# A change to a kernel

A Trainium2 kernel in raw Bass. Each change is traced through the code before it is run; then its result is given, and at the end why.

## The inputs

From the reference program:

~~~python
D_MODEL = 1024
BATCH = 1
SEQ = 256
DEPTH = 1
D_MIX = D_MODEL
D_CONV = D_MIX // 2
CONV_GROUPS = 8
CONV_GROUP_DIM = D_CONV // CONV_GROUPS
CONV_WIDTH = 3
GDN_HEADS = 4
GDN_HEAD_DIM = (D_MIX - D_CONV) // GDN_HEADS
GDN_WIDTH = GDN_HEADS * GDN_HEAD_DIM
GDN_CONV_WIDTH = 4
GDN_CHUNK = 64
D_FF = 2816
NORM_EPS = 1e-6
D_IN_PROJ = 3 * D_CONV + 4 * GDN_WIDTH + 2 * GDN_HEADS
CONV_DIM = 1024
CONV_KERNEL = 31
N_HEADS = 8
QK_NOPE_DIM = 128
QK_ROPE_DIM = 64
V_HEAD_DIM = 128
Q_LORA_RANK = 384
KV_LORA_RANK = 256
ROPE_THETA = 10000.0
Q_BLOCK = 128
D_FF_2 = 4 * D_MODEL
N_BRANCHES = 2
EPS = 1e-6
IN_WIDTHS = (2 * CONV_DIM, Q_LORA_RANK, KV_LORA_RANK, QK_ROPE_DIM, N_BRANCHES * D_MODEL)
IN_DIM = sum(IN_WIDTHS)
IN_SPLIT = tuple(int(v) for v in np.cumsum(IN_WIDTHS)[:-1])
_drawn_inputs = setup_inputs
def setup_inputs(seed=0):
    out = dict(first_inputs(seed))
    for name, value in second_inputs(seed + 1).items():
        if name != "x":
            out[name + "_2"] = value
    return out
def setup_inputs(seed=0):
    import zlib
    import numpy as np
    out = dict(_drawn_inputs(seed))
    spreads = {}
    factors = {'gdn_A_log': 3.783,
     'gdn_dt_bias': 8.0,
     'gdn_out_norm': 3.848,
     'ffn2_norm': 3.378,
     'b_ada_2': 3.886,
     'g_pre_mix_2': 7.503,
     'g_post_mix_2': 8.0,
     'g_pre_mlp_2': 8.0,
     'g_post_mlp_2': 8.0,
     'conv_b_2': 52.902,
     'conv_norm_g_2': 7.974,
     'conv_norm_b_2': 64.0,
     'q_norm_g_2': 8.0,
     'kv_norm_g_2': 8.0}
    for name, (base, spread) in spreads.items():
        noise = np.random.default_rng([zlib.crc32(name.encode()), seed]).standard_normal(out[name].shape)
        drawn = base * np.exp(spread * noise) if base else spread * noise
        out[name] = __import__('jax').numpy.asarray(drawn.astype(out[name].dtype))
    for name, factor in factors.items():
        out[name] = (out[name] * factor).astype(out[name].dtype)
    return out
~~~

## The kernel

This version passes the check below. Parts that the changes do not touch are left out, as marked.

~~~python
from contextlib import ExitStack
import math
import numpy as np
import concourse.bass as bass
from concourse import mybir
F32 = mybir.dt.float32
F32R = mybir.dt.float32r
BF16 = mybir.dt.bfloat16
I32 = mybir.dt.int32
ACT = mybir.ActivationFunctionType
ALU = mybir.AluOpType
AX_X = mybir.AxisListType.X
P = 128
T = 256
D = 1024
KT = D // P
EPS = 1e-6
D_FF = 2816
FF_STEPS = D_FF // 256
D_CONV = 512
HEADS = 4
DH = 128
CH = 128
UNITS = HEADS * (T // CH)
LEVELS = 7
MIX_COLS = 3592
TAPS = 31
PAD = TAPS - 1
NH = 8
NOPE = 128
ROPE = 64
Q_LAT = 384
KV_LAT = 256
D_MLP = 4096
# ... lines 35 to 42 stand in the diff
SLOTS = 3
SLAB = 2048
ADA_TILES = 6 * KT
ADA_STEPS = ADA_TILES // 2
ADA_MLP = 4
ADA_EARLY = ADA_STEPS - ADA_MLP
_at = 0
C = {}
for _name, _width in (("ident", P), ("ones", P), ("eps", 1), ("eps_sq", 1), ("inv_freq", 1), ("qk_scale", 1), ("swap", P),
                      ("causal", 3 * P), ("upper", P), ("levels", LEVELS * P), ("row_of", 64), ("grp_row_of", 32),
                      ("row_pick", 8), ("grp_sel", 4 * P), ("restart", T)):
    C[_name] = _at
    _at += _width
N_CONST = _at
N_CONST_FIRST = C["swap"]
N_CONST_BOTH = C["upper"]
CON_FLOATS = max(N_CONST, N_CONST_BOTH + KT * T + 2 * T)
VECS = {}
_rows = [0, 0, 0, 0, 0]
for _g, _name, _n in ((4, "ffn1_norm", 8), (4, "c_2", 8), (0, "mix_norm", 8), (0, "conv_out_norm", 4), (0, "gdn_out_norm", 1),
                      (0, "ffn2_norm", 8), (0, "final_norm", 8), (0, "conv_short_w", 12), (0, "gdn_conv_w", 48),
                      (1, "g_pre_mix_2", 8), (1, "g_post_mix_2", 8), (1, "g_pre_mlp_2", 8), (1, "g_post_mlp_2", 8),
                      (1, "conv_b_2", 8), (1, "conv_norm_g_2", 8), (1, "conv_norm_b_2", 8), (1, "q_norm_g_2", 3),
                      (1, "kv_norm_g_2", 2), (1, "b_ada_2", 48)):
    VECS[_name] = (_g, _rows[_g])
    _rows[_g] += _n
_rows[2] = _rows[3] = 124
STAGE_ROWS = tuple(_rows)
def constants():
# ... lines 72 to 76 left out
    put("ones", np.ones((P, P)))
# ... lines 78 to 109 left out
    restart = np.ones((8, T))
# ... lines 111 to 116 left out
    qk = np.ones((8, 1))
# ... lines 118 to 123 left out
        plan.extend([(name + "_gate", 0), (name + "_up", 0)])
        for k in range(1, FF_STEPS):
            plan.extend([(name + "_gate", k), (name + "_up", k), (name + "_down", k - 1)])
        plan.append((name + "_down", FF_STEPS - 1))
    ffn("ffn1")
    plan.extend([("mix", n) for n in range(15)])
    plan.extend([("mix_out", n) for n in range(4)])
    ffn("ffn2")
    plan.extend([("glu", n) for n in range(8)] + [("lat", n) for n in range(3)])
    plan.extend([("gate_b", 0), ("gate_b", 1), ("gate_b", 2)])
    plan.extend([("uq", n) for n in range(3)] + [("ukv", n) for n in range(2)])
    plan.extend([("gate_b", 3)] + [("gate_a", n) for n in range(4)])
    for phase in ("attn_out", "conv_out", "w_out"):
        plan.extend([(phase, n) for n in range(4)])
    plan.append(("mlp_in", 0))
    for k in range(1, MLP_STEPS):
        plan.extend([("mlp_in", k), ("mlp_out", k - 1)])
    plan.append(("mlp_out", MLP_STEPS - 1))
    return plan
SEQUENCES = {
    "x_high": (("n1_xh", 8), ("n2_xh", 8), ("mo_xh", 4), ("n3_xh", 8), ("h_xh", 8), ("c_xh", 8), ("h2_xh", 8)),
    "x_low": (("n1_xl", 8), ("n2_xl", 8), ("mo_xl", 4), ("n3_xl", 8), ("h_xl", 8), ("c_xl", 8), ("h2_xl", 8)),
    "y_high": (("lat_yh", 5), ("o_yh", 8), ("w_yh", 4)),
    "y_low": (("lat_yl", 5), ("o_yl", 8), ("w_yl", 4)),
    "head_parts": (("mask", 2), ("q", 6), ("k", 4), ("v", 4)),
    "squares": (("n1_sq", 2), ("n2_sq", 4), ("n3_sq", 4), ("f_sq", 4)),
# ... lines 150 to 156 stand in the diff
    "row_banks": (("gate_row", 2), ("z_bank", 4)),
    "row_reads": (("gate_kept", 2), ("z_sq", 4)),
    "row_steps": (("mo_half", 1), ("g_add", 3), ("gate_ready", 1), ("z_total", 2)),
    "roots": (("n1_std", 1), ("n2_std", 1), ("qk_std", 1), ("short_std", 1), ("o_std", 1), ("n3_std", 1),
              ("g_std", 1), ("lat_std", 2), ("ln_std", 1), ("f_std", 1), ("y_std", 1), ("x3_std", 1), ("z_std", 2)),
    "inverses": (("n1_rstd", 1), ("n2_rstd", 1), ("qk_rstd", 1), ("short_rstd", 1), ("o_rstd", 1), ("n3_rstd", 1),
                 ("g_rstd", 1), ("ln_rstd", 1), ("f_rstd", 1), ("y_rstd", 1), ("z_rstd", 2)),
    "resid_ready": (("x_in", 4), ("ffn1_resid", 4), ("mix_resid", 4), ("ffn2_resid", 4), ("x3", 4)),
    "hidden_gate": (("ffn1_gate", FF_STEPS), ("ffn2_gate", FF_STEPS), ("mlp_relu", MLP_STEPS)),
    "hidden_up": (("ffn1_up", FF_STEPS), ("ffn2_up", FF_STEPS)),
    "hidden_silu": (("ffn1_silu", FF_STEPS), ("ffn2_silu", FF_STEPS)),
    "hidden": (("ffn1_h", FF_STEPS), ("ffn2_h", FF_STEPS), ("mlp_sq", MLP_STEPS)),
    "hidden_high": (("ffn1_fh", FF_STEPS), ("ffn2_fh", FF_STEPS), ("mlp_fh", MLP_STEPS)),
    "hidden_low": (("ffn1_fl", FF_STEPS), ("ffn2_fl", FF_STEPS), ("mlp_fl", MLP_STEPS)),
}
SHARED = {}
for _sem, _stages in SEQUENCES.items():
    _n = 0
    for _stage, _count in _stages:
        SHARED[_stage] = (_sem, _n)
        _n += _count
PLAN = slab_plan()
SLAB_OF = {entry: s for s, entry in enumerate(PLAN)}
FIRST = {}
for _s, (_phase, _step) in enumerate(PLAN):
    FIRST.setdefault(_phase, _s)
# ... lines 183 to 210 left out
    def sync(self):
        self.engine.wait_ge(self.semaphore, self.n)
def slab_floats(s):
# ... lines 214 to 218 left out
    return SLAB
def two_blocks(nc, a):
    with ExitStack() as ctx:
# ... lines 222 to 226 left out
        raw = sb("raw", [P, SLOTS, SLAB])
        wh = sb("wh", [P, SLOTS, SLAB], F32R)
        wl = sb("wl", [P, SLOTS, SLAB], F32R)
        resid = sb("resid", [P, KT, T])
        xh = sb("xh", [P, KT, T], F32R)
        xl = sb("xl", [P, KT, T], F32R)
        vec = sb("vec", [P, 4 * P + STAGE_ROWS[4]])
        ada_raw = sb("ada_raw", [P, KT, 256])
        ada_sum = sb("ada_sum", [P, 256])
        ada = sb("ada", [P, ADA_TILES])
        mods = sb("mods", [P, 4, KT])
        c_act = sb("c_act", [P, KT])
        rstd = sb("rstd", [P, T])
        std = sb("std", [P, T])
        zero = sb("zero", [1, 512], BF16)
        fh = sb("fh", [P, 2, T], F32R)
        fl = sb("fl", [P, 2, T], F32R)
        hid = sb("hid", [P, 4, 2 * T])
        a_log = sb("a_log", [4, 2])
        g_cum = sb("g_cum", [4, T])
        beta_row = sb("beta_row", [4, T])
        att_col = sb("att_col", [P, 16])
        with ExitStack() as first:
            work1 = sb("work1", [P, 17600], where=first)
        yh = sb("yh", [P, KT, T], F32R)
        yl = sb("yl", [P, KT, T], F32R)
        work2 = sb("work2", [P, 13552])
        def tiles(ap, n):
            return ap.rearrange("p (n t) -> p n t", n=n)
        pt_mem = ada_raw[:, :, :].rearrange("p k m -> p (k m)")
# ... lines 257 to 262 stand in the diff
        ident, ones = const("ident", P), const("ones", P)
        eps, eps_sq = const("eps", 1), const("eps_sq", 1)
        def col(name, t, rows=P):
            g, r = VECS[name]
            return vec[0:rows, g * P + r + t:g * P + r + t + 1]
        def tap(k, t):
            r = k * KT + t
            return vec[:, (2 + r // 124) * P + r % 124:(2 + r // 124) * P + r % 124 + 1]
        def turned_input(t):
            return ps[t // 2][:, (t % 2) * T:(t % 2 + 1) * T]
        def pair(ap):
            return ap.rearrange("p (m t) -> p m t", m=2)
        def spread(ap, n):
            return ap.unsqueeze(1).to_broadcast([ap.shape[0], n, ap.shape[1]])
        used = {"w1": 0, "w2": 0}
        def w1(n):
            used["w1"] += n
            return work1[:, used["w1"] - n:used["w1"]]
        def w2(n):
            used["w2"] += n
            return work2[:, used["w2"] - n:used["w2"]]
        QW = T + 3
        w_qkvp = w1(12 * QW)
        qkvp = tiles(w_qkvp, 12)
        t_mat, tt_mat, x_mat = (w_qkvp[:, n * 1024:(n + 1) * 1024] for n in range(3))
        qkv = tiles(w1(12 * T), 12)
        w_sq = w1(2048)
# ... lines 290 to 317 left out
        conv = tiles(w2(2048), KT)
# ... lines 319 to 360 left out
        def S(name):
            name = SHARED.get(name, (name, 0))[0]
            if name not in named:
                named[name] = sem("s_" + name)
            return named[name]
        def at(name, count):
            return S(name), count + SHARED.get(name, (name, 0))[1]
        slot_loaded = [sem(f"slot{i}_loaded") for i in range(SLOTS)]
        high_done = sem("high_done")
        low_done = sem("low_done")
# ... lines 371 to 381 left out
        def _(sp):
            def slot(s, k):
                n = SLAB if k != 3 else 1536
                return raw[:, s % SLOTS, 0:n].rearrange("p (k m) -> p k m", k=k)
            def free(s):
                if not isinstance(s, int) or s >= SLOTS:
                    sp.wait_ge(low_done, s - SLOTS + 1)
# ... lines 389 to 455 left out
            for n, c0 in enumerate(MIX_COL):
# ... lines 457 to 472 left out
            for s in range(FIRST["glu"], FIRST["mlp_in"]):
# ... lines 474 to 486 left out
                elif phase == "uq":
                    free(s)
                    for k in range(3):
# ... lines 490 to 492 left out
                        else:
                            dst, src = dst.rearrange("p (h c) -> p h c", h=NH), uq[:, k, :, NOPE:NOPE + ROPE]
                        sp.dma_start(dst, src).then_inc(slot_loaded[s % SLOTS], 16)
                else:
                    free(s)
                    for k in range(2):
                        dst = slot(s, 2)[:, k, :].rearrange("p (h c) -> p h c", h=NH)
# ... lines 500 to 520 left out
        def _(pool):
# ... lines 522 to 543 left out
            for b in range(4):
                pool.wait_ge(*(at("high_part", b + 1) if b < 3 else (high_done, 1)))
                some = slice(512 * b, 512 * b + 512)
                pool.tensor_tensor(wl[:, 0, some], raw[:, 0, some], wh[:, 0, some].bitcast(F32), ALU.subtract)\
                    .then_inc(S("low_part") if b < 3 else low_done, 1)
            squares("n1", "x_in", sq, (0, 1))
            pool.wait_ge(*at("c_act", 1))
            pool.wait_ge(low_done, 3)
# ... lines 552 to 564 left out
            for k in range(3):
                for t in range(4):
                    dst = cc if k == 0 else g_row
                    ins = pool.tensor_scalar(dst[:, t, :], mpad[:, t, k:k + T], col("conv_short_w", 4 * k + t), 0.0, ALU.mult,
                                             ALU.add)
                ps_(ins)
# ... lines 571 to 585 left out
            def step(ins):
                ps_(ins)
# ... lines 588 to 594 left out
            for dst, quarter, shift in ((sines, 0.0, 0.0), (cosines, 0.25, float(np.float32(np.pi / 2)))):
# ... lines 596 to 604 left out
                ins = pool.tensor_scalar(dst, dst, -lim, 0.0, ALU.max, ALU.add)
                if quarter:
                    ins.then_inc(S("angles"), 1)
                else:
                    step(ins)
            pool.wait_ge(*at("ada_taken", ADA_EARLY))
            for g, group in enumerate(POOL_TILES):
                pool.wait_ge(*at("glu", group[-1] // 2 + 1))
                sums = conv[:, group[0]:group[-1] + 1, :]
                for t in group:
                    ins = pool.tensor_scalar(conv[:, t, :], upad[:, t, 0:T], tap(0, t), col("conv_b_2", t), ALU.mult, ALU.add)
                ps_(ins)
                ps_.sync()
                last = TAPS - 1 - SHARED_TAPS * g
                for k in range(1, last + 1):
                    if (g, k) in ACT_TAPS:
                        n = ACT_TAPS.index((g, k))
                        pool.wait_ge(*at("tap_scaled", n + 1))
                        pool.tensor_tensor(sums, sums, tap_mem[n % 3], ALU.add).then_inc(S("tap_added"), 1)
                        pool.wait_ge(*at("tap_added", n + 1))
                        continue
                    for n, t in enumerate(group):
                        ins = pool.tensor_scalar(tap_own[:, n, :], upad[:, t, k:k + T], tap(k, t), 0.0, ALU.mult, ALU.add)
                    ps_(ins)
                    ps_.sync()
                    ins = pool.tensor_tensor(sums, sums, tap_own, ALU.add)
                    if k < last:
                        ps_(ins)
# ... lines 633 to 638 stand in the diff
                modulation(i + ADA_EARLY)
        @block.scalar
        def _(act):
            st = Steps(act, s_astep)
            def cast(s):
                act.wait_ge(slot_loaded[s % SLOTS], landed(s))
                if s >= SLOTS:
                    act.wait_ge(taken, s - SLOTS + 1)
                n = slab_floats(s)
                act.activation(wh[:, s % SLOTS, 0:n], raw[:, s % SLOTS, 0:n], ACT.Copy).then_inc(high_done, 1)
            def cast_in_loop(s, i, per, count):
                act.wait_ge(slot_loaded[s % SLOTS], i * (16 * count) + landed(s))
                act.wait_ge(taken, i * per + (s - SLOTS + 1))
                act.activation(wh[:, s % SLOTS, :], raw[:, s % SLOTS, :], ACT.Copy).then_inc(high_done, 1)
            def norm_in(n, ready, gain):
                for t in range(KT):
                    if t % 2 == 0:
                        act.wait_ge(*at(ready, t // 2 + 1))
                    act.activation(xh[:, t, :], resid[:, t, :], ACT.Copy, scale=col(gain, t)).then_inc(S(n + "_xh"), 1)
            def high_pair(n, ready, gain, b, high):
                act.wait_ge(*at(ready, b + 1))
                for t in (2 * b, 2 * b + 1):
                    act.activation(high[:, t, :], resid[:, t, :], ACT.Copy, scale=col(gain, t)).then_inc(S(n + "_xh"), 1)
            def square_pair(n, b):
                act.activation(sq[:, 2 * b:2 * b + 2, :], resid[:, 2 * b:2 * b + 2, :], ACT.Square).then_inc(S(n + "_sq"), 1)
            def root(n, src, dst, width):
# ... lines 665 to 701 left out
            for b in range(4):
                act.wait_ge(S(f"first_part{b}") if b < 3 else slot_loaded[0], 16)
                some = slice(512 * b, 512 * b + 512)
                act.activation(wh[:, 0, some], raw[:, 0, some], ACT.Copy).then_inc(S("high_part") if b < 3 else high_done, 1)
# ... lines 706 to 840 left out
            act.activation(std[:, :], ps[7][:, 0:T], ACT.Copy).then_inc(S("f_kept"), 1)
            cast(FIRST["glu"] + 2)
            taps_ahead = list(range(len(ACT_TAPS)))
            def scale_taps(count):
                for _ in range(count):
                    n = taps_ahead.pop(0)
                    g, k = ACT_TAPS[n]
                    act.wait_ge(*at("glu", POOL_TILES[g][-1] // 2 + 1))
                    if n >= 3:
                        act.wait_ge(*at("tap_added", n - 2))
                    for j, t in enumerate(POOL_TILES[g]):
                        ins = act.activation(tap_mem[n % 3][:, j, :], upad[:, t, k:k + T], ACT.Copy, scale=tap(k, t))
                    ins.then_inc(S("tap_scaled"), 1)
            for n in range(4):
                s = FIRST["glu"] + 2 * n
                scale_taps((0, 1, 1, 1)[n])
                cast(s + 3)
                scale_taps((0, 1, 1, 1)[n])
                act.wait_ge(taken, s + 2)
                if n:
                    act.wait_ge(*at("glu", n))
                act.activation(hid[:, 0, :], ps[5 + 2 * (n % 2)][:, :], ACT.Sigmoid).then_inc(S("glu_sig"), 1)
                cast(s + 4)
                if n == 0:
                    scale_taps(2)
            act.wait_ge(*at("angles", 1))
            act.activation(sines, sines, ACT.Sin).then_inc(S("rope_tables"), 1)
# ... lines 868 to 874 stand in the diff
                if n < 2:
                    act.activation(lat[:, 2 * n:2 * n + 2, :], pair(bank[:, :]), ACT.Copy).then_inc(S("lat"), 1)
                else:
                    act.activation(lat[:, 4, :], bank[:, 0:T], ACT.Copy).then_inc(S("lat"), 1)
# ... lines 879 to 885 stand in the diff
                act.wait_ge(taken, s + 1)
                act.activation(gate_mem[phase][:, 2 * n:2 * n + 2, :], pair(bank[:, :]), ACT.Copy).then_inc(S("logits"), 1)
            gate_logits("gate_b", 0, ps[5])
            act.wait_ge(*at("lat_stat", 1))
            act.activation(hid[:, 0, 0:T], ps[6][:, 0:T], ACT.Sqrt, scale=1.0 / Q_LAT, bias=eps).then_inc(S("lat_std"), 1)
            act.activation(hid[:, 0, T:2 * T], ps[6][:, T:2 * T], ACT.Sqrt, scale=1.0 / KV_LAT, bias=eps).then_inc(S("lat_std"), 1)
            act.activation(ident_r, ident, ACT.Copy).then_inc(S("mask"), 1)
            act.activation(mask_r, const("causal", P), ACT.Copy).then_inc(S("mask"), 1)
            scale_taps(1)
            def latent(t, gain):
                act.wait_ge(*at("lat_n", 1 if t < 3 else 2))
                act.activation(yh[:, t, :], lat[:, t, :], ACT.Copy, scale=gain).then_inc(S("lat_yh"), 1)
            for t in range(3):
                latent(t, col("q_norm_g_2", t))
            gate_logits("gate_b", 1, ps[4])
            for t in range(3, 5):
                latent(t, col("kv_norm_g_2", t - 3))
            gate_logits("gate_b", 2, ps[5])
            for n in range(3):
                s = FIRST["uq"] + n
                if n != 1:
                    scale_taps(1)
                cast(s + 3)
                act.wait_ge(taken, s + 1)
                dst = qn[:, 4 * n:4 * n + 4, :] if n < 2 else qr_raw[:, :, :]
                for b in range(2):
                    act.activation(dst[:, 2 * b:2 * b + 2, :], pair(ps[QUERY_BANKS[n][b]][:, :]), ACT.Copy, scale=ATT_SCALE)\
# ... lines 913 to 916 left out
            for b, bank in enumerate(KEY_BANKS):
                act.activation(kn[:, 2 * b:2 * b + 2, :], pair(ps[bank][:, :]), ACT.Copy).then_inc(S("k"), 1)
            scale_taps(1)
            act.wait_ge(taken, s + 2)
            act.wait_ge(*at("lat_yl", 5))
            for b, bank in enumerate(VALUE_BANKS):
                act.activation(v[:, b // 2, (b % 2) * 512:(b % 2 + 1) * 512], ps[bank][:, :], ACT.Copy).then_inc(S("v"), 1)
            def attn_exp(h):
# ... lines 925 to 927 left out
                for qt in range(2):
                    w = (qt + 1) * P
                    o = qt * P
                    act.activation(prob[h % 2][:, o:o + w], ps[h % 2][:, o:o + w], ACT.Exp,
                                   bias=att_col[:, 8 * (h % 2) + 2 + qt:8 * (h % 2) + 3 + qt],
                                   accum_out=att_col[:, 8 * (h % 2) + 4 + qt:8 * (h % 2) + 5 + qt]).then_inc(S("att_exp"), 1)
# ... lines 934 to 957 left out
            for h in range(NH):
                if h + 1 < NH:
                    attn_scale(h + 1)
                attn_probs(h)
                if h + 2 < NH:
# ... lines 963 to 969 left out
                elif taps_ahead:
                    scale_taps(1)
            assert not taps_ahead
            attn_out(NH - 1)
# ... lines 974 to 984 left out
            for b in range(4):
                act.wait_ge(*at("ln_cen", b + 1))
                act.activation(ln_squares[:, 2 * b:2 * b + 2, :], conv[:, 2 * b:2 * b + 2, :], ACT.Square).then_inc(S("ln_sq"), 1)
# ... lines 988 to 991 left out
            for t in range(KT):
                act.wait_ge(*at("ln_n", t // 2 + 1))
                act.activation(conv[:, t, :], conv[:, t, :], ACT.Silu, scale=col("conv_norm_g_2", t),
                               bias=col("conv_norm_b_2", t)).then_inc(S("ln_silu"), 1)
                act.wait_ge(*at("ln_silu", t + 1))
                act.activation(xh[:, t, :], conv[:, t, :], ACT.Copy).then_inc(S("c_xh"), 1)
# ... lines 998 to 1068 left out
        def _(dve):
            st = Steps(dve, s_vstep)
            def sub(s):
                n = slab_floats(s)
                dve.wait_ge(high_done, s + 1)
                dve.tensor_tensor(wl[:, s % SLOTS, 0:n], raw[:, s % SLOTS, 0:n], wh[:, s % SLOTS, 0:n].bitcast(F32),
                                  ALU.subtract).then_inc(low_done, 1)
            def sub_in_loop(s, i, per):
                dve.wait_ge(high_done, i * per + (s + 1))
                dve.tensor_tensor(wl[:, s % SLOTS, :], raw[:, s % SLOTS, :], wh[:, s % SLOTS, :].bitcast(F32),
                                  ALU.subtract).then_inc(low_done, 1)
# ... lines 1080 to 1111 left out
            def ffn(name, n):
# ... lines 1113 to 1131 left out
                if name == "ffn1":
                    dve.wait_ge(*at("vec_turned", 2))
                    for g in range(4):
                        ins = dve.tensor_copy(vec[:, g * P:g * P + STAGE_ROWS[g]], ps[6][:, g * P:g * P + STAGE_ROWS[g]])
                    ins.then_inc(S("vec"), 1)
# ... lines 1137 to 1185 left out
            dve.wait_ge(low_done, 1)
# ... lines 1187 to 1197 left out
            for rows_of in (row_scales, b_rows, g_rows):
                ins = dve.tensor_scalar(rows_of, con[:, C["levels"]:C["levels"] + T], 0.0, None, ALU.mult)
            st(ins)
# ... lines 1201 to 1204 left out
            def taps_of(n, taps=range(1, 4)):
                dve.wait_ge(*at("first_tap", 2 * n + 2))
                for k in taps:
                    for t in (2 * n, 2 * n + 1):
                        ins = dve.scalar_tensor_tensor(qkv[:, t, :], qkvp[:, t, k:k + T], col("gdn_conv_w", 12 * k + t),
                                                       qkv[:, t, :], ALU.mult, ALU.add)
                        if k == 3:
                            ins.then_inc(S("conv4_done"), 1)
                    if k < 3:
                        st(ins)
# ... lines 1215 to 1271 left out
            for u in range(UNITS):
                c, h = u // HEADS, u % HEADS
                ins = dve.tensor_scalar(dt_mat[:, u * P:(u + 1) * P], g_row[:, h, c * CH:(c + 1) * CH], cols[:, u:u + 1], 0.0,
                                        ALU.subtract, ALU.min)
            st(ins)
# ... lines 1277 to 1290 left out
            for b in range(2):
                dve.wait_ge(*at("at_mm", b + 1))
                ins = dve.tensor_tensor(at_mat[:, b * 512:(b + 1) * 512], ps[b][:, :], dt_mat[:, b * 512:(b + 1) * 512], ALU.mult)
            ins.then_inc(S("at_done"), 1)
# ... lines 1295 to 1321 left out
            def level(i, last=False):
# ... lines 1323 to 1328 left out
                for b in range(2):
                    for n, m in enumerate((t_mat, tt_mat)):
# ... lines 1331 to 1347 left out
            for b in range(2):
                dve.wait_ge(*at("short_spread", b + 1))
                bank = ps[(6, 0)[b]]
                for t in (2 * b, 2 * b + 1):
                    ins = dve.scalar_tensor_tensor(cb[:, t, :], cc[:, t, :], col("conv_out_norm", t),
                                                   bank[:, (t % 2) * T:(t % 2 + 1) * T], ALU.mult, ALU.mult)
                ins.then_inc(S("short_out"), 1)
# ... lines 1355 to 1361 left out
            half_slab = slice(0, SLAB // 2)
            rest_slab = slice(SLAB // 2, SLAB)
            def sub_part(s, some):
                return dve.tensor_tensor(wl[:, s % SLOTS, some], raw[:, s % SLOTS, some], wh[:, s % SLOTS, some].bitcast(F32),
                                         ALU.subtract)
            dve.wait_ge(high_done, s0 + 14 + 3 + 1)
            sub_part(s0 + 14 + 3, half_slab).then_inc(S("mo_half"), 1)
# ... lines 1369 to 1380 left out
            sub_part(s0 + 14 + 3, rest_slab).then_inc(low_done, 1)
# ... lines 1382 to 1390 left out
            sub(FIRST["mix_out"] + 3 + 3)
            ffn("ffn2", "n3")
            scale = ps[6][:, T:2 * T]
            dve.wait_ge(*at("ffn2_resid", 4))
            inverse("g", scale, std[:, :])
            for n in range(KT + 1):
                if n < KT:
                    dve.scalar_tensor_tensor(scaled_input(n), resid[:, n, :], mods[:, 0, n:n + 1], scale, ALU.mult, ALU.mult)\
                        .then_inc(S("h_f"), 1)
                t = n - 1
                if t < 0:
                    continue
                dve.wait_ge(*at("h_xh", t + 1))
                dve.scalar_tensor_tensor(xl[:, t, :], scaled_input(t), ada[:, t:t + 1], xh[:, t, :].bitcast(F32), ALU.add,
                                         ALU.subtract).then_inc(S("h_xl"), 1)
            sub(FIRST["glu"] + 2)
            dve.wait_ge(*at("upads", 1))
            taps_left = [(group, k) for group in DVE_TILES for k in range(TAPS)]
            def convolve(n):
                for _ in range(min(n, len(taps_left))):
                    group, k = taps_left.pop(0)
                    for t in group:
                        if k == 0:
                            ins = dve.tensor_scalar(conv_sum(t), upad[:, t, 0:T], tap(0, t), col("conv_b_2", t),
                                                    ALU.mult, ALU.add)
                        else:
# ... lines 1417 to 1424 stand in the diff
                dve.wait_ge(*at("glu_sig", n + 1))
                dve.tensor_tensor(upad[:, 2 * n:2 * n + 2, PAD:PAD + T], pair(ps[4 + 2 * (n % 2)][:, :]), pair(hid[:, 0, :]),
                                  ALU.mult).then_inc(S("glu"), 1)
                if n:
                    dve.wait_ge(*at("glu", max(n, 2)))
                    convolve((2, 6, 6)[n - 1])
                sub(s + 4)
            dve.wait_ge(*at("glu", 4))
            for n in range(3):
                sub(FIRST["lat"] + n + 3)
                convolve(3)
            sub(SLAB_OF["gate_b", 0] + 3)
            dve.wait_ge(*at("lat_std", 2))
            def low_latent(t, gain):
                dve.wait_ge(*at("lat_yh", t + 1))
                dve.scalar_tensor_tensor(yl[:, t, :], lat[:, t, :], gain, yh[:, t, :].bitcast(F32), ALU.mult, ALU.subtract)\
                    .then_inc(S("lat_yl"), 1)
            st(dve.reciprocal(hid[:, 0, 0:T], hid[:, 0, 0:T]))
            st.sync()
            dve.tensor_tensor(lat[:, 0:3, :], lat[:, 0:3, :], spread(hid[:, 0, 0:T], 3), ALU.mult).then_inc(S("lat_n"), 1)
            st(dve.reciprocal(hid[:, 0, T:2 * T], hid[:, 0, T:2 * T]))
            for t in range(3):
                low_latent(t, col("q_norm_g_2", t))
            st.sync()
            dve.tensor_tensor(lat[:, 3:5, :], lat[:, 3:5, :], spread(hid[:, 0, T:2 * T], 2), ALU.mult).then_inc(S("lat_n"), 1)
            dve.wait_ge(*at("lat_n", 2))
# ... lines 1451 to 1480 left out
            def attn_norm(h):
                c = 8 * (h % 2)
                dve.wait_ge(*at("att_exp", 2 * (h + 1)))
# ... lines 1484 to 1488 left out
            def centre():
# ... lines 1490 to 1492 left out
                for b in range(4):
                    dve.tensor_tensor(conv[:, 2 * b:2 * b + 2, :], conv[:, 2 * b:2 * b + 2, :], spread(rstd[:, :], 2),
# ... lines 1495 to 1500 left out
            for h in range(NH):
                if h + 1 < NH:
                    attn_norm(h + 1)
                convolve(1)
                if h + 2 < NH:
# ... lines 1506 to 1511 left out
            attn_rest(NH - 2)
            convolve(2)
            attn_rest(NH - 1)
            convolve(len(taps_left))
            sub(SLAB_OF[LATE_GATES[3]] + 3)
            dve.wait_ge(*at("long_conv", len(POOL_TILES)))
            for k in range(TAPS - SHARED_TAPS, TAPS):
                for t in POOL_TILES[1]:
                    ins = dve.scalar_tensor_tensor(conv[:, t, :], upad[:, t, k:k + T], tap(k, t), conv[:, t, :], ALU.mult, ALU.add)
                if k < TAPS - 1:
                    st(ins)
                    st.sync()
                else:
                    ins.then_inc(S("conv_done"), 1)
            sub(SLAB_OF[LATE_GATES[4]] + 3)
            def mix_b(n):
                dve.wait_ge(taken, FIRST["attn_out"] + n + 1)
                dve.wait_ge(*at("gates", 2))
                dve.tensor_tensor(kn[:, 2 * n:2 * n + 2, :], pair(ps[4 + n % 2][:, :]), gate_mem["gate_b"][:, 2 * n:2 * n + 2, :],
                                  ALU.mult).then_inc(S("mixed_b"), 1)
            s = FIRST["attn_out"]
            mix_b(0)
            mix_b(1)
            centre()
            sub(s + 3)
            sub(s + 4)
            inverse("ln", rstd[:, :], kr_raw)
            dve.wait_ge(*at("ln_cen", 4))
            for b in range(4):
                dve.tensor_tensor(conv[:, 2 * b:2 * b + 2, :], conv[:, 2 * b:2 * b + 2, :], spread(rstd[:, :], 2), ALU.mult)\
                    .then_inc(S("ln_n"), 1)
            mix_b(2)
# ... lines 1544 to 1551 stand in the diff
            def low_mixed(n):
                dve.wait_ge(*at("w_yh", n + 1))
                dve.tensor_tensor(yl[:, 2 * n:2 * n + 2, :], kn[:, 2 * n:2 * n + 2, :], yh[:, 2 * n:2 * n + 2, :].bitcast(F32),
                                  ALU.subtract).then_inc(S("w_yl"), 1)
            for n in range(4):
                s = FIRST["conv_out"] + n
                dve.wait_ge(taken, s + 1)
                st(dve.tensor_tensor(pair(hid[:, n, :]), pair(ps[4 + n % 2][:, :]), gate_mem["gate_a"][:, 2 * n:2 * n + 2, :],
                                     ALU.mult))
                st.sync()
                dve.wait_ge(*at("mixed_b", 4))
                dve.tensor_tensor(kn[:, 2 * n:2 * n + 2, :], kn[:, 2 * n:2 * n + 2, :], pair(hid[:, n, :]), ALU.add)\
                    .then_inc(S("mixed"), 1)
                if n < 3:
                    sub(s + 3)
                dve.wait_ge(*at("mixed", n + 1))
                low_mixed(n)
            inverse("f", std[:, :], std[:, :])
            sub(FIRST["conv_out"] + 3 + 3)
            def first_block(tiles_of):
                for t in tiles_of:
                    st(dve.scalar_tensor_tensor(resid[:, t, :], resid[:, t, :], col("final_norm", t), std[:, :], ALU.mult, ALU.mult))
            def gained(n, src, gain, done):
                for t in (2 * n, 2 * n + 1):
                    ins = dve.tensor_scalar(qn[:, t, :], src(t), mods[:, gain, t:t + 1], None, ALU.mult)
                ins.then_inc(S(done), 1)
            for n in range(4):
# ... lines 1579 to 1586 left out
            for b in range(4):
                both = slice(2 * b, 2 * b + 2)
# ... lines 1589 to 1594 left out
            for t in range(KT):
                ins = dve.tensor_scalar(qn[:, t, :], resid[:, t, :], mods[:, 2, t:t + 1], None, ALU.mult)
            st(ins)
# ... lines 1598 to 1619 left out
            def last_gate():
                g, r = VECS["b_ada_2"]
                gate = slice(2 * ADA_EARLY, ADA_TILES)
# ... lines 1623 to 1685 left out
        def _(pe):
            def wide(s, bank, x, y, tile_ready=None, tile_base=0, slab=None, m_tiles=2, inputs=range(KT),
                     by_tile=False, low_ready=None):
                slab = s if slab is None else slab
                pe.wait_ge(*(low_ready or (low_done, s + 1)))
# ... lines 1691 to 1694 left out
                for m, k in order:
                    if tile_ready is not None and m == 0:
                        pe.wait_ge(*at(tile_ready, tile_base(k)))
                    for j, (w, r) in enumerate(((h, x), (h, y), (l, x))):
# ... lines 1699 to 1703 left out
            def half_slab(s, m, bank):
                pe.wait_ge(low_done, s + 1)
                h, l = (w[:, s % SLOTS, :].rearrange("p (k m) -> p k m", k=KT) for w in (wh, wl))
                for k in range(KT):
                    for j, (w, r) in enumerate(((h, xh), (h, xl), (l, xh))):
# ... lines 1709 to 1713 left out
            def first_slab(bank):
                h, l = (w[:, 0, :].rearrange("p (k m) -> p k m", k=KT) for w in (wh, wl))
                for b in range(4):
                    if b in (1, 2):
                        turn_input(b + 1)
                    for k in (2 * b, 2 * b + 1):
                        pe.wait_ge(*at("n1_xl", k + 1))
                        for m in range(2):
                            for j, r in enumerate((xh, xl)):
                                pe.matmul(bank[:, m * T:(m + 1) * T], h[:, k, m * P:(m + 1) * P], r[:, k, :],
                                          start=(m == 0 and k == 0 and j == 0), stop=False, skip_group_check=True)
                    pe.wait_ge(*(at("low_part", b + 1) if b < 3 else (low_done, 1)))
# ... lines 1726 to 1730 left out
            def deep(s, slab=None):
                slab = s if slab is None else slab
                pe.wait_ge(low_done, s + 1)
# ... lines 1734 to 1746 left out
            def deep_rows(s, slab):
                pe.wait_ge(low_done, s + 1)
# ... lines 1749 to 1756 left out
            def column_sums(n, src, k_tiles, out, ready, signal=True, by_pair=False):
                pe.wait_ge(*at(*ready))
                for k in range(k_tiles):
                    if by_pair and k % 2 == 0 and k:
                        pe.wait_ge(*at(ready[0], ready[1] + k // 2))
                    mm = pe.matmul(out, ones, src(k), start=(k == 0), stop=(k == k_tiles - 1), skip_group_check=True)
                if signal:
                    mm.then_inc(S(n + "_stat"), 1)
            def keep_busy(count, bank):
                for _ in range(count):
                    pe.matmul(ps[bank][:, 0:T], ones, con[:, C["levels"]:C["levels"] + T], start=True, stop=True,
# ... lines 1768 to 1770 left out
            def modulate(step):
                pe.wait_ge(*at("ada_free", step + 1))
                for m in range(2):
                    mm = pe.matmul(ps[7][:, bass.ds(step * 2 + m, 1)], ada_sum[:, m * P:(m + 1) * P], ones[:, 0:1], start=True,
                                   stop=True, skip_group_check=True)
                mm.then_inc(S("ada_taken"), 1)
            def square_sums(n):
                for b in range(4):
                    pe.wait_ge(*at(n + "_add", b + 1))
                    mm = pe.matmul(ps[6][:, 0:T], ones, sq[:, 2 * b, :], start=(b == 0), stop=(b == 3), skip_group_check=True)
                mm.then_inc(S(n + "_stat"), 1)
            def ffn(name, n, high, low, prev_free):
# ... lines 1783 to 1788 left out
                if name == "ffn1":
                    for k in range(KT):
                        if k % 2 == 0:
                            pe.wait_ge(*(at("n1_sq", k // 2 + 1) if k < 4 else at("n1_sq_last", k // 2 - 1)))
                        mm = pe.matmul(ps[6][:, 0:T], ones, sq[:, k, :], start=(k == 0), stop=(k == KT - 1), skip_group_check=True)
# ... lines 1794 to 1822 left out
                pe.wait_ge(low_done, s + 1)
# ... lines 1824 to 1904 left out
            for q, src in enumerate((g_cum, beta_row)):
# ... lines 1906 to 2001 left out
            def first_block_sums(b):
                pe.wait_ge(*at("f_sq", b + 1))
                for k in (2 * b, 2 * b + 1):
                    mm = pe.matmul(ps[7][:, 0:T], ones, f_squares[:, k, :], start=(k == 0), stop=(k == KT - 1), skip_group_check=True)
                if b == 3:
                    mm.then_inc(S("f_stat"), 1)
            for k in (0, 2, 4, 6, 7):
                pe.wait_ge(*(at("g_add", k // 2 + 1) if k < 6 else at("fg_sq", k + 1)))
                mm = pe.matmul(ps[6][:, 0:T], ones, qn[:, k, :], start=(k == 0), stop=(k == KT - 1), skip_group_check=True)
# ... lines 2011 to 2033 left out
            for k in range(3):
                pe.matmul(ps[6][:, 0:T], ones, lat_sq[:, k, :], start=(k == 0), stop=(k == 2), skip_group_check=True)
            for k in range(2):
                mm = pe.matmul(ps[6][:, T:2 * T], ones, lat_sq[:, 3 + k, :], start=(k == 0), stop=(k == 1), skip_group_check=True)
# ... lines 2038 to 2044 left out
            for n in range(3):
                s = FIRST["uq"] + n
                pe.wait_ge(low_done, s + 1)
# ... lines 2048 to 2050 left out
                for m in range(4):
                    for k in range(3):
                        if n == 0 and m == 0:
                            pe.wait_ge(*at("lat_yl", k + 1))
                        for j, (w, r) in enumerate(((h, yh), (h, yl), (l, yh))):
# ... lines 2056 to 2060 left out
            pe.wait_ge(low_done, s + 1)
# ... lines 2062 to 2065 left out
            for m in range(NH):
                for k in range(2):
                    for j, (w, r) in enumerate(((h, yh), (h, yl), (l, yh))):
# ... lines 2069 to 2075 left out
            pe.wait_ge(low_done, s + 2)
            h, l = (w[:, (s + 1) % SLOTS, :].rearrange("p (k m) -> p k m", k=2) for w in (wh, wl))
            for b, bank in enumerate(VALUE_BANKS):
# ... lines 2079 to 2081 left out
                for k in range(2):
                    for j, (w, r) in enumerate(((h, yh), (h, yl), (l, yh))):
# ... lines 2084 to 2086 left out
            def scores(h):
                if h >= 2:
                    pe.wait_ge(*at("att_exp", 2 * (h - 1)))
# ... lines 2090 to 2121 left out
            scores(1)
            half_slab(SLAB_OF[LATE_GATES[0]], 1, ps[3])
            for h in range(NH):
                if h + 2 < NH:
                    scores(h + 2)
                turn(h)
                if h % 2 == 0:
                    n = h // 4 + 1
                    if h % 4 == 0:
                        pe.wait_ge(*at("logits", n + 2 if n > 1 else 3))
                    half_slab(SLAB_OF[LATE_GATES[n]], h // 2 % 2, ps[5])
                if h:
                    weigh(h - 1)
            pe.wait_ge(*at("logits", 6))
            wide(SLAB_OF[LATE_GATES[3]], ps[5], xh, xl)
            weigh(NH - 1)
            pe.wait_ge(*at("att_pt", NH - 1))
            wide(SLAB_OF[LATE_GATES[4]], ps[6], xh, xl)
            def four(phase, x, y, freed, first=None, base=one, start_free=None, between=None):
                for n in range(4):
                    if n < 2 and start_free:
                        pe.wait_ge(*at(*start_free[n]))
                    if n >= 2:
                        pe.wait_ge(*at(freed, n - 1))
                    wide(FIRST[phase] + n, ps[4 + n % 2], x, y, first if n == 0 else None, base,
                         by_tile=(n == 0 and phase != "attn_out"))
                    if between:
# ... lines 2149 to 2159 stand in the diff
                        pe.wait_ge(*(at("ln_add", k // 2 + 1) if k < 4 else at("ln_sq", k // 2 + 1)))
                        mm = pe.matmul(ps[1][:, 0:T], ones, ln_squares[:, k, :], start=(k == 0), stop=(k == KT - 1),
                                       skip_group_check=True)
                    mm.then_inc(S("ln_stat"), 1)
            four("attn_out", yh, yl, "mixed_b", "o_yl", one, start_free=(("o_yl", 7), ("logits", 8)), between=norm_sums)
            four("conv_out", xh, xl, "mixed", "c_xl", one, start_free=(("mixed_b", 3), ("mixed_b", 4)))
            def y_sums(n):
                for b in ((), (0,), (1,), (2, 3))[n]:
                    pe.wait_ge(*(at("y_add", b + 1) if b < 3 else at("y_sq", 4)))
                    for k in (2 * b, 2 * b + 1)[:1 if b < 3 else 2]:
                        mm = pe.matmul(ps[6][:, 0:T], ones, v_sq[:, k, :], start=(k == 0), stop=(k == KT - 1),
                                       skip_group_check=True)
                if n == 3:
                    mm.then_inc(S("y_stat"), 1)
            pe.wait_ge(*at("ln_rstd", 1))
            four("w_out", yh, yl, "y_gained", "w_yl", lambda k: k // 2 + 1, start_free=(("mixed", 3), ("mixed", 4)), between=y_sums)
            keep_busy(3, 0)
            pe.wait_ge(*at("y_gained", 4))
            pe.wait_ge(*at("y_std", 1))
            for tk in range(2):
                mm = pe.transpose(ps[5][:, tk * P:(tk + 1) * P], std[:, tk * P:(tk + 1) * P], ident)
            mm.then_inc(S("y_col"), 1)
            pe.wait_ge(*at("y_eps", 1))
            pe.matmul(ps[7][:, 0:T], ones, y_eps, start=True, stop=False, skip_group_check=True)
            def x3_sums(b):
                pe.wait_ge(*at("x3_sq", b + 1))
                for k in (2 * b, 2 * b + 1):
                    mm = pe.matmul(ps[7][:, 0:T], ones, v_sq[:, k, :], start=False, stop=(k == KT - 1), skip_group_check=True)
# ... lines 2188 to 2214 left out
            for k in range(ADA_MLP * SLOTS + 1, MLP_STEPS):
# ... lines 2216 to 2218 left out
                if k == MLP_STEPS - 1:
# ... lines 2220 to 2226 left out
                    for tk in range(2):
                        mm = pe.matmul(ps[7][:, T + tk:T + tk + 1], z_eps[:, tk * P:(tk + 1) * P], ones[:, 0:1], start=(tk == 0),
# ... lines 2229 to 2233 left out
            pe.wait_ge(low_done, N_SLABS)
# ... lines 2235 to 2255 left out
~~~

## The check

Each version is built for the chip and then run in the instruction-level simulator with its race detector on. The run must end, and the outputs must be finite and agree with the reference within bounds. A version can fail by a data race, a semaphore race, a deadlock, NaN or inf, wrong values, a read of memory that it has not written, or a refusal by the build. The simulator fills memory that was never written with NaN and refuses most reads of bytes that still belong to an earlier tile.

## Change 1, to the kernel above

~~~diff
--- before.py
+++ after.py
@@ -35,8 +35,8 @@
 MLP_STEPS = D_MLP // 256
 POOL_TILES = ((0, 1), (6, 7))
 DVE_TILES = ((2, 3), (4, 5))
-SHARED_TAPS = 6
-ACT_TAPS = [(0, k) for k in range(1, TAPS) if k % 2] + [(1, k) for k in range(1, TAPS - SHARED_TAPS) if k % 7 in (1, 4)]
+SHARED_TAPS = 5
+ACT_TAPS = [(0, k) for k in range(1, TAPS) if k % 2] + [(1, k) for k in range(1, TAPS - 1 - SHARED_TAPS) if k % 7 in (1, 4)]
 LATE_GATES = (("gate_b", 3), ("gate_a", 0), ("gate_a", 1), ("gate_a", 2), ("gate_a", 3))
 N_VEC = 20
 ATT_SCALE = float((NOPE + ROPE) ** -0.5)
@@ -150,7 +150,8 @@
     "gate_steps": (("ab_abs", 1), ("ab_one", 1), ("g_cum", 1), ("b_low", 1), ("g_low", 1)),
     "gate_curves": (("picks", 1), ("ab_exp", 1), ("ab_ln", 1), ("beta", 2), ("g_high", 1), ("grp_picks", 1)),
     "scale_rows": (("qk_row", 1), ("short_row", 1), ("o_row", 1)),
-    "pair_sums": (("n2_add", 4), ("n3_add", 4), ("ln_add", 2), ("y_add", 3)),
+    "conv_steps": (("conv_mid", 2), ("conv_done", 1)),
+    "pair_sums": (("n2_add", 4), ("n3_add", 4), ("mean_add", 3), ("ln_add", 2), ("y_add", 3)),
     "ffn_banks": (("ffn1_bank", 3), ("ffn2_bank", 3)),
     "sums": (("n1_stat", 1), ("n2_stat", 1), ("qk_stat", 1), ("short_stat", 1), ("o_stat", 1), ("n3_stat", 1),
              ("g_stat", 1), ("f_stat", 1), ("lat_stat", 1), ("ln_stat", 1), ("y_stat", 1), ("x3_stat", 1), ("z_stat", 1)),
@@ -257,6 +258,7 @@
         tap_mem = [tiles(pt_mem[:, 6 * P + n * 2 * T:6 * P + (n + 1) * 2 * T], 2) for n in range(2)]
         tap_mem.append(tiles(hid[:, 1, :], 2))
         tap_own = tiles(con[:, N_CONST_BOTH + KT * T:N_CONST_BOTH + KT * T + 2 * T], 2)
+        mean_pairs = (tap_own[:, 0, :], tap_own[:, 1, :], tap_mem[0][:, 0, :])
         ps = [ctx.enter_context(nc.psum_tensor(f"ps{i}", [P, 512], F32)) for i in range(8)]
         def const(name, width, rows=P):
             return con[0:rows, C[name]:C[name] + width]
@@ -633,6 +635,11 @@
                         ps_.sync()
                     else:
                         ins.then_inc(S("long_conv"), 1)
+            pool.wait_ge(*at("long_conv", 2))
+            for b, total in enumerate(mean_pairs):
+                if b:
+                    pool.wait_ge(*at("conv_mid", b))
+                pool.tensor_tensor(total, conv[:, 2 * b, :], conv[:, 2 * b + 1, :], ALU.add).then_inc(S("mean_add"), 1)
             add_pairs("ln", "ln_sq", ln_squares, (0, 1))
             add_pairs("y", "y_sq", v_sq, (0, 1, 2))
             with pool.Fori(0, ADA_MLP) as i:
@@ -868,7 +875,7 @@
             act.activation(cosines, cosines, ACT.Sin).then_inc(S("rope_tables"), 1)
             s = FIRST["lat"]
             for n in range(3):
-                scale_taps(2)
+                scale_taps((2, 1, 0)[n])
                 cast(s + n + 3)
                 act.wait_ge(taken, s + n + 1)
                 bank = ps[4 + n % 2]
@@ -879,7 +886,7 @@
                     act.activation(kr_raw, bank[:, T:2 * T], ACT.Copy).then_inc(S("lat"), 1)
             act.wait_ge(*at("lat", 4))
             act.activation(lat_sq, lat[:, :, :], ACT.Square).then_inc(S("lat_sq"), 1)
-            scale_taps(1)
+            scale_taps(2)
             def gate_logits(phase, n, bank):
                 s = SLAB_OF[phase, n]
                 cast(s + 3)
@@ -1417,8 +1424,12 @@
                             dst = conv_sum(t) if k < TAPS - 1 else conv[:, t, :]
                             ins = dve.scalar_tensor_tensor(dst, upad[:, t, k:k + T], tap(k, t), conv_sum(t),
                                                            ALU.mult, ALU.add)
-                    st(ins)
-                    st.sync()
+                    if k == TAPS - 1:
+                        ins.then_inc(S("conv_mid"), 1)
+                        dve.wait_ge(*at("conv_mid", DVE_TILES.index(group) + 1))
+                    else:
+                        st(ins)
+                        st.sync()
             for n in range(4):
                 s = FIRST["glu"] + 2 * n
                 sub(s + 3)
@@ -1544,8 +1555,11 @@
             for t in range(KT):
                 dve.wait_ge(*at("c_xh", t + 1))
                 dve.tensor_tensor(xl[:, t, :], conv[:, t, :], xh[:, t, :].bitcast(F32), ALU.subtract).then_inc(S("c_xl"), 1)
-                if t == 3:
-                    sub(s + 5)
+                if t in (1, 2, 3, 4):
+                    dve.wait_ge(high_done, s + 5 + 1)
+                    ins = sub_part(s + 5, slice((t - 1) * SLAB // 4, t * SLAB // 4))
+                    if t == 4:
+                        ins.then_inc(low_done, 1)
                 if t == 5:
                     mix_b(3)
             sub(s + 6)
@@ -2149,11 +2163,13 @@
                         between(n)
             def norm_sums(n):
                 if n == 1:
+                    pe.wait_ge(*at("att_exp", 2 * NH))
+                    for b, total in enumerate(mean_pairs):
+                        pe.wait_ge(*at("mean_add", b + 1))
+                        pe.matmul(ps[0][:, 0:T], ones, total, start=(b == 0), stop=False, skip_group_check=True)
                     pe.wait_ge(*at("conv_done", 1))
-                    pe.wait_ge(*at("att_exp", 2 * NH))
-                    for k in range(KT):
-                        mm = pe.matmul(ps[0][:, 0:T], ones, conv[:, k, :], start=(k == 0), stop=(k == KT - 1),
-                                       skip_group_check=True)
+                    for k in (6, 7):
+                        mm = pe.matmul(ps[0][:, 0:T], ones, conv[:, k, :], start=False, stop=(k == KT - 1), skip_group_check=True)
                     mm.then_inc(S("ln_mean"), 1)
                 if n == 2:
                     for k in (0, 2, 4, 5, 6, 7):
~~~

### Trace

1. Diff in order.
 - Constants: `SHARED_TAPS` 6→5; the bound in `ACT_TAPS` gains `- 1`.
 - Semaphores: `conv_steps` (`conv_mid` 2, `conv_done` 1) is new; `mean_add` 3 is inserted into `pair_sums` before `ln_add`.
 - `mean_pairs`: two halves of `tap_own` (in `con`) and `tap_mem[0][:, 0, :]` (in `ada_raw`).
 - Pool: three pair additions of `conv` tiles 0 to 5.
 - ACT: `scale_taps` counts in the latent stage, 2,2,2 then 1 become 2,1,0 then 2.
 - DVE `convolve`: the last tap of a group signals `conv_mid` instead of `st`.
 - DVE: `sub(s + 5)` becomes four quarters at t = 1..4.
 - PE `norm_sums(1)`: eight matmuls become three on pair sums plus tiles 6 and 7, in `ps[0]`.

2. Tap coverage. Pool group 0 has last = 30, group 1 has last = 31-1-5 = 25. DVE finishes tiles 6 and 7 with `range(TAPS - SHARED_TAPS, TAPS)` = 26..30. Taps 0..25 and 26..30 meet without gap or overlap. `ACT_TAPS` still uses range(1, 25): 15 odd taps for group 0, and 1, 4, 8, 11, 15, 18, 22 for group 1, so 22. Is tap 25 (25 % 7 = 4) lost or left without `long_conv`? It is outside the list, so Pool computes it through `tap_own`; the `else` branch then increments `long_conv`. Had it been in the list, `continue` would have skipped that increment. The bound closes it.

3. Tap supply. ACT issues 2 + 2 + 2 + 2 = 8 in the GLU stage, 2 + 1 + 0 = 3, then 2, then 1, 2 in `uq`, 1 after the keys: 17. Five are left for `elif taps_ahead: scale_taps(1)` over eight heads, against three formerly. `assert not taps_ahead` needs at least five heads on that branch. The head of that `if` lies in lines 963 to 969, left out; the printed lines show eight trips and no contradiction.
 Can the later supply deadlock? Tap n waits `tap_added` n-2, which Pool posts after tap n-3 in the same order; Pool waits only on `glu` and `tap_scaled` there. No cycle appears.

4. `conv_mid`. DVE reaches (group (2,3), 30), increments to 1 and waits for 1; then (group (4,5), 30) goes to 2 and waits for 2. `conv_done` maps to value 3, posted only at k = 30 of the shared loop, after `convolve(len(taps_left))`. All three increments come from DVE, each earlier one waited on before the next. Can PE's wait for 3 be met early? No. The earlier tile of the pair precedes the signalling instruction in a strict FIFO, and the old `st(ins)` also tagged only the last. `st.sync` is replaced by an equivalent wait.

5. `mean_add`. Offsets in `pair_sums`: n2 0, n3 4, mean 8, ln 11, y 13. Pool's shown additions post 9, 10, 11 before `add_pairs("ln", ...)`, and every `ln_add` wait goes through `at`, so it shifts with the table. Nothing mixes the increments.

6. Operands of the pair sums. `pool.wait_ge(*at("long_conv", 2))` covers tiles 0 and 1 and the last read of `tap_own`, whose addition carries that increment. Tiles 2 and 3 wait `conv_mid` 1, tiles 4 and 5 wait `conv_mid` 2. DVE's shared taps touch only `POOL_TILES[1]` = 6, 7, disjoint. All operands are SBUF; the Trainium skill page "GPSIMD Engine Reference" forbids only PSUM, and each core works its own partitions, so the inputs need only the waits found here.
 Is `tap_mem[0]` still in use? It holds `pt_mem` columns 768..1279. Pool waited `tap_added` on every ACT tap, so all 22 are written and consumed before the write at 768..1023.

7. Life of those columns afterwards. `ada_raw` is reloaded for the late modulation; can the DMA land before PE reads pair sum 2? The reload lines are left out, but SP's slab loop ends with `w_out` 3, whose `free` needs low_done for `w_out` 0. DVE runs that `sub(s + 3)` only after `dve.wait_ge(taken, s + 1)` for `conv_out` 0, which PE issues after `norm_sums(1)`. PE's matmuls complete in program order, so loads following that loop come after the read. `tap_own` has no other printed writer after this point.

8. PE. `att_exp` 16 is awaited before the `start=True` matmul on `ps[0]`, so the exponent reads of the bank are finished. Then waits 9, 10, 11, and `conv_done` before tiles 6, 7. Sum: (0+1)+(2+3)+(4+5)+6+7, all eight. Flags: start only at b = 0, stop at k = 7; one group in the bank, consecutive. `centre` rewrites `conv` only after the mean, which follows all Pool reads by way of `mean_add`.
 Could PE hang on Pool? Pool needs `conv_mid` 2 and `long_conv` 2; DVE awaited `long_conv` before `conv_done` already, and posts `conv_mid` before it. No new dependence on PE arises.

9. Quarters. s = `FIRST["attn_out"]`; slab s+5 is `conv_out` 1. t = 1: 0..512; t = 2: 512..1024; t = 3: 1024..1536; t = 4: 1536..2048, with `low_done` on the last. `sub_part` is defined earlier in the same block. The wl slot is (s+5) % 3, that of s+2; `high_done` s+6 follows a cast that waited `taken` s+3, so PE has left slab s+2.
 The wait moves from t = 3 to t = 1: could ACT need c_xl 3 first? The printed ACT loop waits on `ln_n` and its own `ln_silu`. The `ln_n` increments precede this DVE loop. Cast s+5 needs `taken` s+3; PE needs `mixed_b` 1 for attn_out 2, already posted. No cycle. `sub(s + 6)` still comes afterwards, so `low_done` keeps its order.

10. Weighing. No printed line yields a fault. The riskiest new access is Pool's write and PE's read of `tap_mem[0][:, 0, :]` inside `ada_raw`; `tap_added` closes its front, and the `low_done` chain through `taken` closes its back for loads after the slab loop. The tap assertion remains partly unseen. The forecast is a pass.

Verdict before the run: it passes the check (chance of passing: 80 in 100).

### Result

The version passed the check. It also gave the right result on a Trainium2 chip.

## Why change 1 passed

A near version deadlocked:

~~~text
DeadlockException: Deadlock detected!
simulate(): machine quiescent with 48 timeline(s) still parked — deadlock:
  core 0 I-1643: parked on SemWait { wait: SyncWait { sync_type: semaphore, id: 210, ant_name: Some("s_ln_cen"), wait_mode: sem_ge_imm, wait_value: Some(1), wait_reg: None }, receive_overhead_ns: 8 }
  core 0 I-2830: parked on SemWait { wait: SyncWait { sync_type: semaphore, id: 143, ant_name: Some("s_long_conv"), wait_mode: sem_ge_imm, wait_value: Some(2), wait_reg: None }, receive_overhead_ns: 7 }
[cut]
~~~

From that version to this one:

~~~diff
--- before.py
+++ after.py
@@ -37,5 +37,5 @@
 DVE_TILES = ((2, 3), (4, 5))
 SHARED_TAPS = 5
-ACT_TAPS = [(0, k) for k in range(1, TAPS) if k % 2] + [(1, k) for k in range(1, TAPS - SHARED_TAPS) if k % 7 in (1, 4)]
+ACT_TAPS = [(0, k) for k in range(1, TAPS) if k % 2] + [(1, k) for k in range(1, TAPS - 1 - SHARED_TAPS) if k % 7 in (1, 4)]
 LATE_GATES = (("gate_b", 3), ("gate_a", 0), ("gate_a", 1), ("gate_a", 2), ("gate_a", 3))
 N_VEC = 20
~~~

The fragile place is how Pool's group 1 ends. With `SHARED_TAPS = 5`, `last = TAPS - 1 - SHARED_TAPS * g` is 25. In Pool's loop, a tap found in `ACT_TAPS` ends at `continue`, so it never reaches the `else` that does `ins.then_inc(S("long_conv"), 1)`. Tap 25 satisfies `k % 7 in (1, 4)`, since 25 % 7 = 4. The new bound `range(1, TAPS - 1 - SHARED_TAPS)` stops at 24. Pool therefore computes tap 25 itself and posts the second `long_conv`. Group 0 ends at tap 30, which is even, so it posts the first.

The near version's `range(1, TAPS - SHARED_TAPS)` reaches 25 and skips that post. Its message shows I-2830 parked on `s_long_conv` for 2. The message does not name the engine: Pool waits there for the pair sums, and DVE waits for the same value through `len(POOL_TILES)`. Both would stall. I-1643, parked on `s_ln_cen` for 1, is likely ACT's square loop, downstream of the mean. The rule comes from the code: the last tap of a Pool group must not be an ACT tap. The kernel before the change kept it with last tap 24, and 24 % 7 = 3.

The trace in hindsight. Step 2 decided it: it found that tap 25, had it been in the list, would hit `continue` and skip the `long_conv` increment, which is what the near run shows.

Step 7 is false in "DVE runs that `sub(s + 3)` only after `dve.wait_ge(taken, s + 1)` for `conv_out` 0". In that trip s + 3 is `conv_out` 3; the slab `w_out` 0 is subtracted in trip n = 1, after `taken` for `conv_out` 1. The order claimed still follows.

Step 3 is false in "Pool waits only on `glu` and `tap_scaled` there": it also waits on its own `tap_added` and `ps_` steps.

Step 3's head branch and step 7's reload rested on left-out lines. The pass settles the build assertion, and finds no fault in the reload in the simulator; the chip run gave right values.

To carry over. When a change moves the last trip of a loop whose shared-work branch ends in `continue`, test whether that last index falls in the shared list, because the completion increment may stand only on the other branch.
